# A change to a kernel

A Trainium2 kernel in raw Bass. Each change is traced through the code before it is run; then its result is given, and at the end why.

## The inputs

From the reference program:

~~~python
D_MODEL = 1024
BATCH = 1
SEQ = 256
DEPTH = 2
HEAD_DIM = 64
N_HEADS = D_MODEL // HEAD_DIM
ATTN_WIDTH = N_HEADS * HEAD_DIM
ATTN_SCALE = HEAD_DIM ** -0.5
N_MIXERS = 4
Q_BLOCK = 128
ROW_CHUNK = 128
REL_BUCKETS = 32
REL_MAX_DIST = 2048
DILATED_PAIRS = ((128, 1), (512, 4), (2048, 16))
SB_CLIP = 60.0
NSA_KV_HEADS = 4
NSA_GROUP = N_HEADS // NSA_KV_HEADS
NSA_KV_WIDTH = NSA_KV_HEADS * HEAD_DIM
NSA_CMP_LEN = 32
NSA_CMP_STRIDE = 16
NSA_CMP_HIDDEN = 256
NSA_SEL_BLOCK = 64
NSA_TOP_N = 16
NSA_WINDOW = 512
MOBA_BLOCK = 256
MOBA_TOP_K = 3
N_EXPERTS = 16
N_GROUPS = 4
EXPERTS_PER_GROUP = N_EXPERTS // N_GROUPS
MOE_TOP_K = 2
D_EXPERT = 256
MOE_BLOCK = 256
DEEPNORM_ALPHA = (2 * DEPTH) ** 0.25
DEEPNORM_BETA = (8 * DEPTH) ** -0.25
LN_EPS = 1e-5
NEG_INF = -1e30
FORCED_SCORE = 1e9
GROUP_HEADS = 4
GROUP_WIDTH = D_MODEL // N_GROUPS
HEAD_DIM_2 = GROUP_WIDTH // GROUP_HEADS
MIX_WIDTH = N_GROUPS * GROUP_WIDTH
CONV_WIDTH = 3
RWKV_DECAY_RANK = 64
RET_CHUNK = 128
def setup_inputs(seed=0):
    out = dict(first_inputs(seed))
    for name, value in second_inputs(seed + 1).items():
        if name != "x":
            out[name + "_2"] = value
    return out
def setup_inputs(seed=0):
    import zlib
    import numpy as np
    out = dict(_drawn_inputs(seed))
    spreads = {}
    factors = {'ffn1_norm_2': 3.624,
     'rwkv_w2_f_2': 8.0,
     'rwkv_w2_b_2': 8.0,
     'rwkv_a0_f_2': 4.785,
     'rwkv_a0_b_2': 4.973,
     'rwkv_a2_f_2': 4.368,
     'rwkv_a2_b_2': 4.38,
     'rwkv_k_k_2': 21.942,
     'rwkv_k_a_2': 5.891,
     'rwkv_lnx_g_2': 8.0,
     'rwkv_lnx_b_2': 30.454,
     'ret_gn_g_2': 7.527,
     'mla_q_a_norm_2': 8.0,
     'mla_kv_a_norm_2': 8.0,
     'ffn2_norm_2': 5.382,
     'final_norm_2': 8.29}
    for name, (base, spread) in spreads.items():
        noise = np.random.default_rng([zlib.crc32(name.encode()), seed]).standard_normal(out[name].shape)
        drawn = base * np.exp(spread * noise) if base else spread * noise
        out[name] = jnp.asarray(drawn.astype(out[name].dtype))
    for name, factor in factors.items():
        out[name] = (out[name] * factor).astype(out[name].dtype)
    return out
~~~

## The kernel

This version passes the check below. Parts that the changes do not touch are left out, as marked.

~~~python
from contextlib import ExitStack
import concourse.bass as bass
import numpy as np
from concourse import mybir
F32 = mybir.dt.float32
F32R = mybir.dt.float32r
I32 = mybir.dt.int32
U32 = mybir.dt.uint32
ALU = mybir.AluOpType
ACT = mybir.ActivationFunctionType
AX_X = mybir.AxisListType.X
P = 128
SEQ = 256
TILES = SEQ // P
D = 1024
KC = D // P
HD = 64
HEADS = 16
PAIRS = HEADS // 2
GROUPS = 3
# ... lines 21 to 26 left out
EUNIT = 2 * D
# ... lines 28 to 31 left out
SLOTS = 4
NEG = -1e30
SB_CLIP = 60.0
CH = 64
MIX_HEADS = 4
U_CHUNKS = 30
(U_CX, U_CB, U_CC, U_RQ, U_RK, U_RV, U_RG, U_QA, U_CKV, U_KR, U_R, U_K, U_V, U_WD, U_AD, U_GD) = (
    0, 2, 4, 6, 8, 10, 12, 14, 17, 18, 19, 21, 23, 25, 26, 27)
# ... lines 40 to 51 left out
def constants():
# ... lines 53 to 65 left out
    same = (r // HD) == (c // HD)
    out["ones_head"] = same * 1.0
    out["ones"] = np.ones((P, SEQ))
    out["sb_mask"] = (c > P - 1 - r) * 1.0
# ... lines 70 to 81 stand in the diff
    out["keep"] = np.tile(np.concatenate([t % CH != 0, t % CH != CH - 1])[None] * 1.0, (P, 1))
    inv_r = 10000.0 ** (-(np.arange(32, dtype=np.float32)) / np.float32(32))
    inv_m = 10000.0 ** (-(np.arange(16, dtype=np.float32)) / np.float32(16))
    out["inv"] = np.stack([np.tile(inv_r.astype(np.float32), 4), np.tile(inv_m.astype(np.float32), 8)], 1)
    out["eps"] = np.tile(np.array([[1e-5, 1e-6, 64e-5, 1.0, 0.0]]), (P, 1))
    dist = 255 - np.arange(3 * P)
# ... lines 88 to 94 left out
    half = lambda m: np.ascontiguousarray((m * 0x3F80).astype(np.uint16)).view(np.float32)
# ... lines 96 to 102 left out
    out["before"] = np.tile(lower4.reshape(1, 16), (P, 1))
# ... lines 104 to 107 left out
K_IOTA, K_SEL, K_ROW, K_TRI, K_ONE, K_GRP, N_PLACE = 0, 640, 656, 661, 725, 789, 795
def layout(inputs):
    f = {k: np.asarray(v) for k, v in inputs.items()}
    def rows(w):
# ... lines 112 to 190 left out
def build_kernel(nc, d, out):
    ctx = ExitStack()
    consts = constants()
    with ctx:
        def sb(name, shape, dt=F32):
            return ctx.enter_context(nc.sbuf_tensor(name, shape, dt))
        def sem(name):
            return ctx.enter_context(nc.semaphore(name))
        base = nc.sbuf_base + -nc.sbuf_base % 32
        def place(name, at, shape, dt=F32):
            return nc.alloc_sbuf_tensor_at(name, shape, dt, offset=base + 4 * at)
        n_tab = sum(consts[k].shape[1] for k in CONST_ORDER)
        plan, at = {}, 0
# ... lines 204 to 226 left out
        psum = ctx.enter_context(nc.psum_tensor("psum", [P, 8, 512], F32))
        rel_dram = nc.dram_tensor("rel_dram", [HEADS, GROUPS * 3 * P], F32, kind="Internal").ap()
        at, T = 0, {}
# ... lines 230 to 233 left out
        def carve(at, *shape):
            size = int(np.prod(shape))
            v = scratch[:, at:at + size]
            names = "abcd"[:len(shape)]
            if len(shape) == 1:
                return v
            return v.rearrange(f"p ({' '.join(names)}) -> p {' '.join(names)}",
                               **{n: s for n, s in zip(names[1:], shape[1:])})
# ... lines 242 to 323 left out
        def load_units(sp, units, n, floats, first_waits=None):
            r = sync_ring
            turns = n // SLOTS
            first = r.next
            lanes = [(first + k) % SLOTS for k in range(SLOTS)]
            def load(k, s, value, src):
                if not isinstance(value, int) or value > 0:
                    sp.wait_ge(ring_free[s], value)
                sp.dma_start(ring[:, s, 0:floats], src).then_inc(ring_full[s], 16)
# ... lines 333 to 339 left out
            if turns - start > 1:
                with sp.Fori(0, turns - start) as i:
                    for k, s in enumerate(lanes):
                        src = units[bass.ds(i * SLOTS + (start * SLOTS + k), 1)].rearrange("o p n -> (o p) n")
# ... lines 344 to 351 left out
        DIL_V = GROUPS
        def load_dilated(sp):
            for u in (0, DIL_V, 1, 2):
                src = d["dil_v"][0] if u == DIL_V else d["dil_qk"][0, u]
                sp.dma_start(ring[:, u, 0:unit_floats(u)], src).then_inc(ring_full[u], 16)
# ... lines 357 to 383 left out
        def act_split(j, i=0, floats=UNIT):
            s = (act_ring.next + j) % SLOTS
            nc.scalar.wait_ge(ring_full[s], i * 16 + 16 * (act_ring.count[s] + j // SLOTS + 1))
            nc.scalar.copy(ring_hi[:, s, 0:floats], ring[:, s, 0:floats]).then_inc(high_ready, 1)
# ... lines 388 to 400 left out
        def dve_add():
            nc.vector.wait_ge(acc_ready, dve_u.acc + 1)
            dve_u.acc += 1
            for t in range(TILES):
                nc.vector.tensor_tensor(x[:, t, :], x[:, t, :], acc[:, t, :], ALU.add).then_inc(acc_used, 1)
        def dve_norm(update, ln=False, rms=False, gain=None, turn=True, flip=False):
# ... lines 407 to 503 left out
        def pe_turn(rows, flip=False, counted=True, warm=0):
# ... lines 505 to 521 left out
                                last = nc.tensor.transpose(dst, src, T["ident"])
# ... lines 523 to 544 left out
        def pe_project_some(slots, units, first=True, last_units=True, ready=None, value=0):
# ... lines 546 to 561 left out
        def end_project(bank=0):
# ... lines 563 to 854 left out
                v.tensor_scalar(diag[:, t, :], T["ident"], slot[:, t:t + 1], None, ALU.mult)
# ... lines 856 to 1116 left out
            def body(p, par, more):
                qk = lambda g: more and project_qk(p + 1, g)
                vv = lambda t: more and project_v(p + 1, t)
                scores(p, 0, par); scores(p, 1, par); qk(0)
                turn_probs(p, 0, par); scores(p, 2, par); vv(0)
                weigh(p, 0, par); turn_probs(p, 1, par); vv(1)
                scores(p, 3, par); weigh(p, 1, par); turn_probs(p, 2, par); qk(1)
                weigh(p, 2, par); turn_probs(p, 3, par); qk(2); weigh(p, 3, par)
# ... lines 1125 to 1187 left out
            def body(p, par, more, more2):
                vv = lambda t: more and take_v(p + 1, t, 1 - par)
                biased_max(p, 0, par); biased_max(p, 1, par)
                normalise(p, 0, par); normalise(p, 1, par); more and split(p + 1, 1)
                biased_max(p, 2, par); vv(0); normalise(p, 2, par); vv(1)
                biased_max(p, 3, par); normalise(p, 3, par); more and split(p + 1, 2)
                if more2:
                    split(p + 2, 0)
                    split(p + 2, DIL_V)
                if not more:
                    dve_split(0, floats=2 * D)
                    dve_output(0)
                v.wait_ge(o_ready, p + 1)
                dst = oT[:, bass.ds(p, 1), :].rearrange("p o (t n) -> p (o t) n", t=TILES)
                v.tensor_copy(dst, psum[:, 7, 0:SEQ].rearrange("p (t n) -> p t n", t=TILES)[:, :, ::-1])\
                 .then_inc(o_copied, 1)
# ... lines 1204 to 1226 left out
        def act_dilated():
            act = nc.scalar
            def take_qk(p, g, par):
# ... lines 1230 to 1232 left out
                act.copy(qk_sb[:, par, g, SEQ:2 * SEQ], psum[:, 0, SEQ:2 * SEQ]).then_inc(qk_copied, 1)
# ... lines 1234 to 1238 left out
            def take_probs(p, u, par):
                a, t = divmod(u, 2)
                act.wait_ge(probsT_ready, 4 * p + u + 1)
                src = psum[:, 5:7, :].rearrange("p b c -> p (b c)")[:, 0:GROUPS * width(t)]
                act.copy(probsT[:, a, unit_cols(t)], src).then_inc(probsT_copied, 1)
            def split(p, u):
                n = unit_floats(u)
                act.wait_ge(ring_full[u], 16 * p + 16)
                act.copy(unit_hi(u), ring[:, u, 0:n]).then_inc(high_ready, 1)
            def body(p, par, more, more2):
                qk = lambda g: more and take_qk(p + 1, g, 1 - par)
                exps(p, 0, par); exps(p, 1, par); more and split(p + 1, 1); qk(0)
                take_probs(p, 0, par); exps(p, 2, par); take_probs(p, 1, par); more and split(p + 1, 2)
                exps(p, 3, par); take_probs(p, 2, par); more2 and split(p + 2, 0); qk(1)
                more2 and split(p + 2, DIL_V)
                if not more:
                    act_split(0, floats=2 * D)
                    act_output(0, v_copied, TILES * PAIRS)
                take_probs(p, 3, par)
                qk(2)
# ... lines 1259 to 1274 left out
        def pool_rows(n, rows=2):
# ... lines 1276 to 1279 left out
        def pool_bias():
            pool = nc.gpsimd
            pool.wait_ge(rel_stored, 16)
            def load(p, par):
                for a in range(2):
                    src = bass.AP(tensor=rel_dram.tensor, offset=p * (2 * GROUPS * 3 * P) + a * GROUPS * 3 * P,
# ... lines 1286 to 1294 left out
        def pe_sticks():
# ... lines 1296 to 1310 left out
            def project_v(p):
# ... lines 1312 to 1314 left out
                for t in range(TILES):
                    for k in range(KC):
                        tok, cols = slice(t * P, (t + 1) * P), slice(k * 384 + 2 * P, k * 384 + 3 * P)
# ... lines 1318 to 1321 left out
            def scores(p, a):
# ... lines 1323 to 1328 left out
                first = pe.matmul(psum[:, 2 + a, 0:P], q[:, 0:P], k[:, P:SEQ], start=True, stop=True)
                if a == 0:
                    first.then_inc(ring_free[slots[p % SLOTS][0]], 1)
# ... lines 1332 to 1422 left out
        def act_sticks():
            act = nc.scalar
            def take_qk(p, par):
                act.wait_ge(qk_ready, GROUPS * PAIRS + p + 1)
                act.copy(sb_qk[:, par, :], psum[:, 0, :]).then_inc(qk_copied, 1)
# ... lines 1428 to 1449 left out
            for p in range(PAIRS):
                if p + 1 < PAIRS:
                    logs(p + 1)
                for a in range(2):
                    act.wait_ge(probsT_ready, 4 * PAIRS + p * 2 + (a + 1))
                    act.copy(sb_aT[:, a, :], psum[:, 4 + a, 0:3 * P]).then_inc(probsT_copied, 1)
# ... lines 1456 to 1465 left out
        uT = carve(0, 28, SEQ)
        rope = carve(20736, 4, SEQ)
        B0 = 28 * SEQ
# ... lines 1469 to 1476 left out
        M0 = B0 + 7680
# ... lines 1478 to 1480 left out
        ml_t = carve(B0 + 2560, MIX_HEADS, SEQ)
        ml_kr = carve(B0, 2, SEQ)
        ml_v = carve(M0 + 3584, TILES, SEQ)
# ... lines 1484 to 1498 stand in the diff
        rw_S = rowf[:, 1024:1536].rearrange("p (d n) -> p d n", d=4)
        rw_G = rowf[:, 1536:2048].rearrange("p (d n) -> p d n", d=4)
        rw_ks = uT[:, 16:18, :]
        rw_U = uT[:, U_WD:U_WD + 2, :].rearrange("p c n -> p (c n)").rearrange("p (d n) -> p d n", d=4)
        rw_Sc = carve(18 * SEQ, 4, HD)
        rw_PC = place("rw_PC", plan["PC"], [P, 4, 4])[:]
        rw_om = place("rw_om", plan["om"], [P, 2])[:]
        pr_lw, pr_a = carve(B0, 4, SEQ), carve(B0 + 1024, 4, SEQ)
        pr_L, pr_E1 = carve(B0 + 2048, 4, SEQ), carve(B0 + 3072, 4, SEQ)
# ... lines 1508 to 1523 left out
        rw_mats, rw_masked, rw_N, rw_T0 = sem("rw_mats"), sem("rw_masked"), sem("rw_N"), sem("rw_T0")
        rw_Yr, rw_Yc, rw_ZT, rw_Tn = sem("rw_Yr"), sem("rw_Yc"), sem("rw_ZT"), sem("rw_Tn")
        rw_BKr, rw_BKc = sem("rw_BKr"), sem("rw_BKc")
        rw_Gr, rw_Gc_v, rw_Gc_a = sem("rw_Gr"), sem("rw_Gc_v"), sem("rw_Gc_a")
# ... lines 1528 to 1534 stand in the diff
            return buf.unsqueeze(1)
        def col(l, c, n=1):
            return vec[:, l, c:c + n]
# ... lines 1538 to 1569 left out
        def pe_inputs(l):
            pe = nc.tensor
            def body(i, units, first, slots):
                for u in range(units):
                    s, turn = slots[u]
                    pe.wait_ge(low_ready, 4 * i + (base + first // 3 + u + 1))
                    for c in range(3):
                        m = 3 * u + c
                        if first + m >= 28:
                            continue
                        if m >= 4:
                            pe.wait_ge((u_copied_v, u_copied_a)[m % 2], 6 * i + 14 * l + (first + m - 4) // 2 + 1)
                        for k in range(KC):
                            cols = slice(k * 384 + c * P, k * 384 + (c + 1) * P)
                            last = products(psum[:, m % 4, 0:SEQ], ring_hi[:, s, cols], ring_lo[:, s, cols],
                                            xT_hi[:, k, :], xT_lo[:, k, :], start=(k == 0), stop=(k == KC - 1))
                        last.then_inc(u_ready, 1)
                    pe.matmul(psum[0:1, 4, 0:1], zero[:, 0:1], zero[:, 0:1], start=True, stop=True)\
                      .then_inc(ring_free[s], 1)
                n = min(3 * units, 28 - first)
                pe.wait_ge(u_copied_v, 6 * i + 14 * l + (first + n) // 2)
                pe.wait_ge(u_copied_a, 6 * i + 14 * l + (first + n) // 2)
# ... lines 1592 to 1596 left out
        def take_inputs(engine, copy, odd, copied, split, l):
            def body(i, n, first):
                for m in range(odd, n, 2):
                    engine.wait_ge(u_ready, 12 * i + 28 * l + first + m + 1)
                    dst = uT[:, first + m, :] if isinstance(i, int) else \
                        uT[:, bass.ds(i * 12 + m, 1), :].rearrange("p o n -> p (o n)")
                    copy(dst, psum[:, m % 4, 0:SEQ]).then_inc(copied, 1)
                    if n == 12 and m + 2 >= m // 3 * 3 + 3:
                        split(m // 3 + 2, i)
# ... lines 1606 to 1631 left out
        def pe_retention(l):
# ... lines 1633 to 1648 left out
            for h in range(MIX_HEADS):
                c, a = divmod(h, 2)
                rows = slice(a * HD, (a + 1) * HD)
# ... lines 1652 to 1666 left out
        def dve_retention(l):
# ... lines 1668 to 1674 left out
            v.tensor_tensor(rt_r, rt_r, rt_t, ALU.add).then_inc(rt_roped, 1)
            for h in range(MIX_HEADS):
                v.wait_ge(rt_scores, MIX_HEADS * l + h + 1)
                for kt in range(TILES):
                    at = h * 3 * P + (1 - kt) * P
# ... lines 1680 to 1697 left out
        def act_retention(l):
# ... lines 1699 to 1703 left out
            act.copy(rt_v.rearrange("p t n -> p (t n)"), psum[:, 2, :]).then_inc(rt_v_copied, 1)
            act.activation(ml_n, uT[:, U_QA:U_QA + 4, :], ACT.Square).then_inc(ml_squared, 1)
# ... lines 1706 to 1716 left out
        def pe_latent(l):
# ... lines 1718 to 1721 left out
            for h in range(MIX_HEADS):
                dst = slice(h % 2 * SEQ, (h % 2 + 1) * SEQ)
# ... lines 1724 to 1758 left out
        def act_latent(l):
            act = nc.scalar
            act.wait_ge(ml_qkv, l + 1)
            act.copy(ml_q, psum[:, 4:6, :].rearrange("p b (h n) -> p (b h) n", h=2)).then_inc(ml_q_copied, 1)
# ... lines 1763 to 1769 left out
            for h in range(MIX_HEADS):
                act.wait_ge(ml_pT_ready, MIX_HEADS * l + h + 1)
                act.copy(ml_pT[:, h, :, :].rearrange("p k n -> p (k n)"), psum[:, h, :]).then_inc(ml_pT_copied, 1)
        def dve_latent(l):
# ... lines 1774 to 1788 left out
            v.tensor_tensor(ml_q[RR], ml_q[RR], ml_t[RR], ALU.add).then_inc(ml_roped, 1)
# ... lines 1790 to 1804 left out
            v.wait_ge(ml_o, l + 1)
            v.tensor_copy(oT[:, 4:6, :], psum[:, 4:6, 0:SEQ]).then_inc(ml_done, 1)
# ... lines 1807 to 1814 stand in the diff
            pe.matmul(psum[:, 6, :], T["ones_head"], pr_t[:, 0:2, :].rearrange("p c n -> p (c n)"),
                      start=True, stop=True).then_inc(rw_knorm, 1)
            pe.wait_ge(rw_act, l + 1)
            for dd in range(2):
                rows = slice(dd * HD, (dd + 1) * HD)
                for c in range(2):
                    dst = slice(c * SEQ, (c + 1) * SEQ)
# ... lines 1822 to 1836 left out
            for c in range(2):
                for t in range(TILES):
                    last = pe.transpose(psum[:, 2, t * SEQ + c * P:t * SEQ + (c + 1) * P],
                                        uT[:, U_V + c, t * P:(t + 1) * P], T["ident"])
            last.then_inc(rw_vr, 1)
            pe_project_some(slots, (1, 2), first=False)
            end_project(3)
            pe.wait_ge(rw_prep, l + 1)
# ... lines 1845 to 1892 stand in the diff
                        n = 4 * dp + 2 * t + w
# ... lines 1894 to 1958 stand in the diff
            pe.matmul(psum[:, 7, :], T["ones_head"], pr_t2.rearrange("p c n -> p (c n)"), start=True, stop=True)\
              .then_inc(rw_css, 1)
            pe_project_some(slots, (3,), ready=(rw_half, rw_done), value=l + 1)
            end_project()
        pr_t2 = rw_G.rearrange("p d n -> p (d n)").rearrange("p (c n) -> p c n", c=2)
        def act_rwkv(l):
# ... lines 1965 to 1968 left out
            act.activation(uT[:, U_GD, :], uT[:, U_GD, :], ACT.Sigmoid).then_inc(rw_act, 1)
# ... lines 1970 to 1974 left out
            for dd in range(2):
                for c in range(2):
                    dp, src = 2 * dd + c, slice(c * SEQ, (c + 1) * SEQ)
                    act.activation(pr_lw[:, dp, :], psum[:, dd, src], ACT.Sigmoid, bias=col(l, V_W0 + dp))
                    last = act.activation(pr_a[:, dp, :], psum[:, 2 + dd, src], ACT.Sigmoid, bias=col(l, V_A0 + dp))
            last.then_inc(rw_sig, 1)
            act.wait_ge(rw_gr, l + 1)
            act.copy(rw_g.rearrange("p c n -> p (c n)"), psum[:, 0, :])
            act.wait_ge(rw_vr, l + 1)
            act.copy(rw_v.rearrange("p t n -> p (t n)"), psum[:, 2, :])
            act.wait_ge(rw_L, l + 1)
# ... lines 1986 to 2008 stand in the diff
            act.activation(rw_kk, psum[:, 7, :].rearrange("p (c n) -> p c n", c=2), ACT.Sqrt, bias=eps["gn"],
                           scale=1.0 / HD).then_inc(rw_cdev, 1)
        def dve_rwkv(l):
# ... lines 2012 to 2021 stand in the diff
            v.reciprocal(pr_t[:, 2:4, :], pr_t[:, 2:4, :])
            v.drain()
            v.tensor_tensor(rw_kk, rw_kk, pr_t[:, 2:4, :], ALU.mult)
            v.tensor_scalar(rw_om, col(l, V_KA, 2), -1.0, 1.0, ALU.mult, ALU.add)
# ... lines 2026 to 2046 left out
            for dd in range(2):
                a = pr_a[:, 2 * dd:2 * dd + 2, :]
                v.tensor_tensor(a, a, rw_kk, ALU.mult)
            tiles = lambda buf: buf.rearrange("p (t n) -> p t n", t=TILES)
            v.wait_ge(rw_exps, 3 * l + 1)
            v.drain()
# ... lines 2053 to 2059 stand in the diff
            v.wait_ge(rw_exps, 3 * l + 3)
            for dp in range(4):
                v.scalar_tensor_tensor(out=rw_AR[:, dp, :, 0, :], in0=tiles(rw_kk[:, dp % 2, :]), scalar=-1.0,
# ... lines 2063 to 2129 stand in the diff
                                   op0=ALU.mult, op1=ALU.add).then_inc(rw_cent, 1)
            v.wait_ge(rw_rk_sum, l + 1)
            v.tensor_tensor(rw_ks, psum[:, 6, :].rearrange("p (c n) -> p c n", c=2), uT[:, U_V:U_V + 2, :], ALU.mult)
            v.wait_ge(rw_cdev, l + 1)
            for c in range(2):
                v.reciprocal(rw_kk[:, c, :], rw_kk[:, c, :])
                v.drain()
                v.scalar_tensor_tensor(out=rw_y[:, c, :], in0=rw_y[:, c, :], scalar=col(l, V_LG + c),
                                       in1=rw_kk[:, c, :], op0=ALU.mult, op1=ALU.mult)
                v.drain()
                v.scalar_tensor_tensor(out=rw_y[:, c, :], in0=rw_y[:, c, :], scalar=col(l, V_LB + c),
                                       in1=rw_ks[:, c, :], op0=ALU.add, op1=ALU.add)
                v.drain()
                v.tensor_tensor(oT[:, 6 + c, :], rw_y[:, c, :], rw_g[:, c, :], ALU.mult)\
                 .then_inc((rw_half, rw_done)[c], 1)
# ... lines 2145 to 2153 left out
        def pool_second_block():
# ... lines 2155 to 2157 left out
            for l in range(DEPTH):
                if l:
                    pool.wait_ge(rw_done, l)
                pool.dma_start(small[:], d["small_w"][l]).then_inc(small_loaded, 16)
            pool.wait_ge(rw_done, DEPTH)
# ... lines 2163 to 2201 left out
        def act_second_block():
            act_rope_tables()
            for l in range(DEPTH):
# ... lines 2205 to 2212 left out
                nc.scalar.wait_ge(rw_done, l + 1)
# ... lines 2214 to 2314 left out
~~~

## The check

Each version is built for the chip and then run in the instruction-level simulator with its race detector on. The run must end, and the outputs must be finite and agree with the reference within bounds. A version can fail by a data race, a semaphore race, a deadlock, NaN or inf, wrong values, a read of memory that it has not written, or a refusal by the build. The simulator fills memory that was never written with NaN and refuses most reads of bytes that still belong to an earlier tile. The race detector takes semaphore waits and drains, with what follows from them, as order. Queue order serves between TensorE's matmuls and transposes, except in the row-tile case below; on another engine it does not order a compute instruction's write after an earlier compute instruction's read, whatever the distance. It also counts as data races, when nothing orders them, two engines on one PSUM bank and 32-partition quadrant, reads included; two matmuls from different row tiles of one tiling mode into one bank and quadrant; and two Pool instructions in which different Q7 cores both read or both write the same 16 partitions, the cores being counted from each operand's start partition. A wait on an engine's compute instruction covers its earlier compute instructions. Most reads of SBUF or PSUM bytes last written under another tensor's name are refused, padding included.

## Change 1, to the kernel above

~~~diff
--- before.py
+++ after.py
@@ -70,12 +70,13 @@
     gamma = 1.0 - 2.0 ** (-5.0 - np.arange(MIX_HEADS))
     dist = np.abs(np.arange(3 * P)[None, :] - P - r)
     out["decay"] = np.concatenate([g ** dist / 8.0 for g in gamma], 1)
-    out["tri"] = np.concatenate([same * (r < c), same * (r <= c), same * (r > c), same * (r >= c)], 1)
+    rh, ch = r % HD, np.arange(HD)[None, :]
+    out["tri"] = np.concatenate([rh < ch, rh <= ch, rh > ch, rh >= ch], 1) * 1.0
     levels = []
     for lower in (True, False):
         for lv in range(6):
             b = 1 << lv
-            a, z = (r, c) if lower else (c, r)
+            a, z = (rh, ch) if lower else (ch, rh)
             levels.append(((a // (2 * b)) == (z // (2 * b))) & (a // b % 2 == 1) & (z // b % 2 == 0))
     out["levels"] = np.concatenate(levels, 1) * 1.0
     t = np.arange(SEQ)
@@ -1484,15 +1485,15 @@
         ml_p = carve(B0 + 4096, MIX_HEADS, TILES, SEQ)
         ml_pT = carve(B0 + 1536, MIX_HEADS, TILES, SEQ)
         ml_m = carve(B0 + 3584, 4, 8)
-        rw_mb = carve(B0, 16, 4 * P)
+        rw_mb = carve(B0, 16, 4 * HD)
         rw_AR = carve(B0 + 8192, 4, TILES, 2, P)
         rw_B, rw_K = carve(B0 + 10240, 4, SEQ), carve(B0 + 11264, 4, SEQ)
         rw_g = carve(B0 + 12288, 2, SEQ)
         rw_y = carve(B0 + 12800, 2, SEQ)
-        rw_T, rw_TT = carve(0, 16, P), carve(2048, 16, P)
+        rw_T, rw_TT = carve(0, 16, HD), carve(2048, 16, HD)
         xT = place("xT_free", plan["xT_hi"], [P, KC, SEQ])
-        rw_Y = xT[:].rearrange("p k n -> p (k n)").rearrange("p (i n) -> p i n", i=16)
-        rw_BK = xT[:].rearrange("p k n -> p (k n)").rearrange("p (d t w n) -> p d t w n", d=4, t=TILES, w=2)
+        rw_Y = xT[:].rearrange("p k n -> p (k n)")[:, 0:16 * HD].rearrange("p (i n) -> p i n", i=16)
+        rw_BK = carve(B0 + 6144, 2048).rearrange("p (d t w n) -> p d t w n", d=4, t=TILES, w=2)
         rowf = rowv[:].rearrange("p k n -> p (k n)")
         rw_v = rowf[:, 0:512].rearrange("p (t n) -> p t n", t=TILES)
         rw_kk = rowf[:, 512:1024].rearrange("p (c n) -> p c n", c=2)
@@ -1528,7 +1529,7 @@
         rw_Ur, rw_Uc_v, rw_Uc_a = sem("rw_Ur"), sem("rw_Uc_v"), sem("rw_Uc_a")
         rw_yr, rw_Sr, rw_Sn = sem("rw_yr"), sem("rw_Sr"), sem("rw_Sn")
         rw_cent, rw_csq, rw_css, rw_cdev = sem("rw_cent"), sem("rw_csq"), sem("rw_css"), sem("rw_cdev")
-        rw_done, rw_T0s = sem("rw_done"), sem("rw_T0s")
+        rw_done, rw_y_taken = sem("rw_done"), sem("rw_y_taken")
         rw_gr, rw_vr, rw_half, rw_rk, rw_rk_sum = sem("rw_gr"), sem("rw_vr"), sem("rw_half"), sem("rw_rk"), sem("rw_rk_sum")
         final_ready = sem("final_ready")
         def both(buf):
@@ -1807,8 +1808,15 @@
         def cell(s):
             return [(d, c4, c4 // 2, c4 % 2) for d, c4 in ((0, s), (1, 3 - s))]
         def index(a, dp, t):
-            return 8 * a + 2 * dp + t
-        PAIRED = [i + 8 * a for i in range(8) for a in range(2)]
+            return 8 * (dp // 2) + 4 * a + 2 * (dp % 2) + t
+        def half(o):
+            return slice(o * HD, (o + 1) * HD)
+        def tiles_of(dd):
+            return slice(8 * dd, 8 * dd + 8)
+        CORNERS = ((0, 0), (1, 1), (0, 1), (1, 0))
+        G_BANK = (0, 7)
+        U_BANK = (1, 5)
+        Y_BANK_RW = (2, 5)
         def pe_rwkv(l):
             pe = nc.tensor
             pe.wait_ge(rw_ksq, l + 1)
@@ -1845,48 +1853,23 @@
             for dd in range(2):
                 for j in range(4):
                     dp, t = 2 * dd + j // 2, j % 2
-                    for a in range(2):
-                        rows = slice(a * HD, (a + 1) * HD)
-                        last = pe.matmul(psum[:, 2 * a + dd, j * P:(j + 1) * P], rw_AR[rows, dp, t, 0, :],
-                                         rw_B[rows, dp, t * P:(t + 1) * P], start=True, stop=True)
-                        if j == 3:
-                            last.then_inc(rw_N, 1)
-            pe.wait_ge(rw_T0, 4 * l + 4)
-            for m in range(0, 16, 2):
-                if m >= 4:
-                    pe.wait_ge(rw_masked, 16 * l + m - 2)
-                dp, t = m // 2 // 2, m // 2 % 2
-                for n, src in enumerate((rw_B, rw_K)):
-                    for a in range(2):
-                        rows = slice(a * HD, (a + 1) * HD)
-                        last = pe.matmul(psum[:, (m + a) % 4, n * SEQ:(n + 1) * SEQ], src[rows, dp, t * P:(t + 1) * P],
-                                         rw_AR[rows, dp, t, :, :].rearrange("p w n -> p (w n)"), start=True, stop=True)
-                        if n == 1:
-                            last.then_inc(rw_mats, 1)
+                    for a, o in CORNERS:
+                        tok = slice(t * P + o * HD, t * P + (o + 1) * HD)
+                        last = pe.matmul(psum[half(o), 2 * dd + a, j * HD:(j + 1) * HD], rw_AR[half(a), dp, t, 0, half(o)],
+                                         rw_B[half(a), dp, tok], start=True, stop=True)
+                last.then_inc(rw_N, 1)
+            def mats(dp):
+                for t in range(TILES):
+                    for n, src in enumerate((rw_B, rw_K)):
+                        for a, o in CORNERS:
+                            tok, at = slice(t * P + o * HD, t * P + (o + 1) * HD), t * SEQ + n * P
+                            dst = psum[half(o), a + 2 * (dp % 2), at:at + P].rearrange("p (w n) -> p w n", w=2)
+                            last = pe.matmul(dst, src[half(a), dp, tok], rw_AR[half(a), dp, t, :, half(o)],
+                                             start=True, stop=True)
+                last.then_inc(rw_mats, 1)
+            pe.wait_ge(rw_T0, 2 * l + 2)
+            mats(0); mats(1)
             pe.wait_ge(acc_used, 2 * pe_u.acc)
-            for lv in range(1, 6):
-                for g in range(4):
-                    if g == 0 and lv == 1:
-                        pe.wait_ge(rw_T0s, l + 1)
-                    if lv > 1:
-                        pe.wait_ge(rw_Tn, 20 * l + 4 * (lv - 2) + g + 1)
-                    for j in range(4):
-                        i = 4 * g + j
-                        last = pe.matmul(psum[:, g, j * P:(j + 1) * P], rw_mb[:, i, 0:P], rw_T[:, i, :],
-                                         start=True, stop=True)
-                    last.then_inc(rw_Yr, 1)
-                for g in range(4):
-                    pe.wait_ge(rw_Yc, 20 * l + 4 * (lv - 1) + g + 1)
-                    for j in range(4 if lv < 5 else 0):
-                        i = 4 * g + j
-                        last = pe.matmul(psum[:, 4 + g, j * P:(j + 1) * P], rw_TT[:, i, :], rw_Y[:, i, :],
-                                         start=True, stop=True)
-                    for j in range(4):
-                        i = 4 * g + j
-                        last = pe.matmul(psum[:, g, j * P:(j + 1) * P], rw_Y[:, i, :], rw_TT[:, i, :],
-                                         start=True, stop=True)
-                    last.then_inc(rw_ZT, 1)
-            pe.wait_ge(rw_Tn, 20 * (l + 1))
             for dp in range(4):
                 for t in range(TILES):
                     for w, src in enumerate((rw_B, rw_K)):
@@ -1894,65 +1877,118 @@
                         last = pe.transpose(psum[:, 4 + n // 4, n % 4 * P:(n % 4 + 1) * P],
                                             src[:, dp, t * P:(t + 1) * P], T["ident"])
             last.then_inc(rw_BKr, 1)
-            for s in range(4):
-                if s == 0:
-                    pe.wait_ge(rw_BKc, l + 1)
+            for dp in range(2, 4):
+                pe.wait_ge(rw_masked, 8 * l + 2 * (dp - 1))
+                mats(dp)
+            pe.wait_ge(rw_BKc, l + 1)
+            def level(lv):
+                first, final = lv == 1, lv == 5
+                def one(dst_bank, left, right, dd, a, o, j):
+                    i = 8 * dd + 4 * a + j
+                    return pe.matmul(psum[half(o), dst_bank, j * HD:(j + 1) * HD], left[half(o), i, 0:HD],
+                                     right[half(o), i, 0:HD], start=True, stop=True)
+                for dd in range(2):
+                    if first:
+                        pe.wait_ge(rw_masked, 8 * l + 4 * (dd + 1))
+                    else:
+                        pe.wait_ge(rw_Tn, 20 * l + 4 * (lv - 2) + 2 * dd + 3)
+                    for order in (((0, 0), (1, 1)), ((0, 1), (1, 0))):
+                        for j in range(4):
+                            for a, o in order:
+                                last = one((4 if first else 0) + 2 * dd + a, rw_mb, rw_T, dd, a, o, j)
+                    last.then_inc(rw_Yr, 1)
+                for dd in range(2):
+                    pe.wait_ge(rw_Yc, 10 * l + 2 * (lv - 1) + dd + 1)
+                    pe.wait_ge(rw_Tn, 20 * l + (dd + 1 if first else 4 * (lv - 2) + 2 * dd + 4))
+                    if final:
+                        for order in (((0, 0), (1, 1)), ((0, 1), (1, 0))):
+                            for j in range(4):
+                                for a, o in order:
+                                    last = one(4 + 2 * dd + a, rw_Y, rw_TT, dd, a, o, j)
+                    else:
+                        for a in range(2):
+                            for j in range(4):
+                                one(2 * dd + a, rw_TT, rw_Y, dd, a, 0, j)
+                                last = one(4 + 2 * dd + a, rw_Y, rw_TT, dd, a, 1, j)
+                            for j in range(4):
+                                one(2 * dd + a, rw_TT, rw_Y, dd, a, 1, j)
+                                last = one(4 + 2 * dd + a, rw_Y, rw_TT, dd, a, 0, j)
+                    last.then_inc(rw_ZT, 1)
+            for lv in range(1, 6):
+                level(lv)
+            pe.wait_ge(rw_Tn, 20 * (l + 1))
+            def v_of(t, c, a):
+                return rw_v[:, t, c * P + a * HD:c * P + (a + 1) * HD]
+            def each(s, body):
+                for c in range(2):
+                    for n in range(2):
+                        for dd, c4, t, o in cell(s):
+                            last = body(dd, 2 * dd + c, c, n if dd == 0 else 1 - n, t, o)
+                return last
+            def g_at(dd, o, c, a):
+                return psum[half(o), G_BANK[dd], c * P + a * HD:c * P + (a + 1) * HD]
+            def u_at(dd, o, c, a):
+                return psum[half(o), U_BANK[dd], c * P + a * HD:c * P + (a + 1) * HD]
+            def s_at(dd, c, a):
+                return psum[half(a), 3 + dd, c * HD:(c + 1) * HD]
+            def y_at(dd, c, a):
+                return psum[half(a), Y_BANK_RW[dd], SEQ + c * HD:SEQ + (c + 1) * HD]
+            def g_values(s):
+                return each(s, lambda dd, dp, c, a, t, o: pe.matmul(
+                    g_at(dd, o, c, a), rw_mb[half(o), index(a, dp, t), 2 * HD:3 * HD], v_of(t, c, a)[half(o)],
+                    start=c == 0 and a == dd, stop=s == 0, skip_group_check=True))
+            def g_state(s):
+                return each(s, lambda dd, dp, c, a, t, o: pe.matmul(
+                    g_at(dd, o, c, a), rw_AR[:, dp, t, 0, half(o)], rw_S[:, dp, half(a)], start=False, stop=True,
+                    skip_group_check=True))
+            def s_values(s):
+                return each(s, lambda dd, dp, c, a, t, o: pe.matmul(
+                    s_at(dd, c, a), rw_BK[half(o), dp, t, 1, half(a)], v_of(t, c, a)[half(o)], start=c == 0, stop=False,
+                    skip_group_check=True))
+            def s_updates(s):
+                return each(s, lambda dd, dp, c, a, t, o: pe.matmul(
+                    s_at(dd, c, a), rw_BK[half(o), dp, t, 0, half(a)], rw_U[half(o), dp, half(a)], start=False, stop=True,
+                    skip_group_check=True))
+            def u_solve(s):
+                return each(s, lambda dd, dp, c, a, t, o: pe.matmul(
+                    u_at(dd, o, c, a), rw_TT[half(o), index(a, dp, t), :], rw_G[half(o), dp, half(a)],
+                    start=True, stop=True))
+            def y_state(s):
+                return each(s, lambda dd, dp, c, a, t, o: pe.matmul(
+                    y_at(dd, c, a), rw_S[:, dp, half(a)], rw_AR[:, dp, t, 1, half(o)], start=c == 0, stop=False,
+                    skip_group_check=True))
+            def y_rest(s):
+                each(s, lambda dd, dp, c, a, t, o: pe.matmul(
+                    y_at(dd, c, a), v_of(t, c, a)[half(o)], rw_mb[half(o), index(a, dp, t), 3 * HD:4 * HD],
+                    start=s == 0 and c == 0, stop=False, skip_group_check=True))
+                return each(s, lambda dd, dp, c, a, t, o: pe.matmul(
+                    y_at(dd, c, a), rw_U[half(o), dp, half(a)], rw_mb[half(o), index(a, dp, t), HD:2 * HD],
+                    start=False, stop=True, skip_group_check=True))
+            for step in range(4):
+                if step == 0:
                     pe.wait_ge(rw_rk, l + 1)
                     pe.matmul(psum[:, 6, :], T["ones_head"], rw_ks.rearrange("p c n -> p (c n)"),
                               start=True, stop=True).then_inc(rw_rk_sum, 1)
+                    g_values(step).then_inc(rw_Gr, 1)
                 else:
-                    pe.wait_ge(rw_Sn, 4 * l + s)
-                for dd, c4, t, o in cell(s):
-                    tok = slice(o * HD, (o + 1) * HD)
-                    for c in range(2):
-                        dp = 2 * dd + c
-                        for a in range(2):
-                            i, hv = index(a, dp, t), slice(a * HD, (a + 1) * HD)
-                            dst = psum[tok, 0, dp * P + a * HD:dp * P + (a + 1) * HD]
-                            pe.matmul(dst, rw_AR[:, dp, t, 0, tok], rw_S[:, dp, hv], start=True, stop=False)
-                            last = pe.matmul(dst, rw_mb[:, i, 2 * P + o * HD:2 * P + (o + 1) * HD],
-                                             rw_v[:, t, c * P + a * HD:c * P + (a + 1) * HD], start=False, stop=True)
-                last.then_inc(rw_Gr, 1)
-                pe.wait_ge(rw_Gc_v, 4 * l + s + 1)
-                pe.wait_ge(rw_Gc_a, 4 * l + s + 1)
-                for dd, c4, t, o in cell(s):
-                    tok = slice(o * HD, (o + 1) * HD)
-                    for c in range(2):
-                        dp = 2 * dd + c
-                        for a in range(2):
-                            i, hv = index(a, dp, t), slice(a * HD, (a + 1) * HD)
-                            last = pe.matmul(psum[tok, 1, dp * P + a * HD:dp * P + (a + 1) * HD],
-                                             rw_TT[:, i, tok], rw_G[:, dp, hv], start=True, stop=True)
-                last.then_inc(rw_Ur, 1)
-                pe.wait_ge(rw_Uc_v, 4 * l + s + 1)
-                pe.wait_ge(rw_Uc_a, 4 * l + s + 1)
-                if s < 3:
-                    for dd, c4, t, o in cell(s):
-                        tok = slice(o * HD, (o + 1) * HD)
-                        for c in range(2):
-                            dp = 2 * dd + c
-                            for a in range(2):
-                                hv = slice(a * HD, (a + 1) * HD)
-                                dst = psum[hv, 3 + dd, c * HD:(c + 1) * HD]
-                                pe.matmul(dst, rw_BK[tok, dp, t, 0, hv], rw_U[tok, dp, hv], start=True, stop=False)
-                                last = pe.matmul(dst, rw_BK[tok, dp, t, 1, hv],
-                                                 rw_v[tok, t, c * P + a * HD:c * P + (a + 1) * HD],
-                                                 start=False, stop=True)
-                    last.then_inc(rw_Sr, 1)
-                for dd, c4, t, o in cell(s):
-                    tok = slice(o * HD, (o + 1) * HD)
-                    for c in range(2):
-                        dp = 2 * dd + c
-                        for a in range(2):
-                            i, hv = index(a, dp, t), slice(a * HD, (a + 1) * HD)
-                            dst = psum[hv, 2, dp * HD:(dp + 1) * HD]
-                            pe.matmul(dst, rw_S[:, dp, hv], rw_AR[:, dp, t, 1, tok], start=True, stop=False)
-                            pe.matmul(dst, rw_U[:, dp, hv], rw_mb[:, i, P + o * HD:P + (o + 1) * HD],
-                                      start=False, stop=False)
-                            last = pe.matmul(dst, rw_v[:, t, c * P + a * HD:c * P + (a + 1) * HD],
-                                             rw_mb[:, i, 3 * P + o * HD:3 * P + (o + 1) * HD], start=False, stop=True)
-                last.then_inc(rw_yr, 1)
-            pe.wait_ge(rw_Sn, 4 * (l + 1))
+                    pe.wait_ge(rw_Sn, 3 * l + step)
+                    g_state(step).then_inc(rw_Gr, 1)
+                if step < 3:
+                    s_values(step)
+                pe.wait_ge(rw_Gc_v, 4 * l + step + 1)
+                pe.wait_ge(rw_Gc_a, 4 * l + step + 1)
+                u_solve(step).then_inc(rw_Ur, 1)
+                if step:
+                    pe.wait_ge(rw_y_taken, 4 * l + step)
+                    y_state(step)
+                pe.wait_ge(rw_Uc_v, 4 * l + step + 1)
+                pe.wait_ge(rw_Uc_a, 4 * l + step + 1)
+                if step < 3:
+                    s_updates(step).then_inc(rw_Sr, 1)
+                y_rest(step).then_inc(rw_yr, 1)
+                if step < 3:
+                    g_values(step + 1)
+            pe.wait_ge(rw_y_taken, 4 * (l + 1))
             pe.matmul(psum[:, 5, :], T["ones_head"], rw_y.rearrange("p c n -> p (c n)"), start=True, stop=True)\
               .then_inc(rw_css, 1)
             pe.wait_ge(rw_csq, l + 1)
@@ -1986,23 +2022,25 @@
             act.activation(pr_E1, pr_L, ACT.Exp).then_inc(rw_exps, 1)
             act.activation(pr_E2, pr_L, ACT.Exp, scale=-1.0).then_inc(rw_exps, 1)
             act.activation(pr_E3, pr_lw, ACT.Exp).then_inc(rw_exps, 1)
-            for lv in range(1, 6):
-                for g in range(4):
-                    act.wait_ge(rw_Yr, 20 * l + 4 * (lv - 1) + g + 1)
-                    if lv > 1:
-                        act.wait_ge(rw_ZT, 20 * l + 4 * (lv - 2) + g + 1)
-                    act.copy(rw_Y[:, 4 * g:4 * g + 4, :].rearrange("p i n -> p (i n)"), psum[:, g, :])\
-                       .then_inc(rw_Yc, 1)
             act.wait_ge(rw_BKr, l + 1)
             act.copy(rw_BK.rearrange("p d t w n -> p (d t w n)"), psum[:, 4:8, :].rearrange("p b n -> p (b n)"))\
                .then_inc(rw_BKc, 1)
+            for lv in range(1, 6):
+                for dd in range(2):
+                    act.wait_ge(rw_Yr, 10 * l + 2 * (lv - 1) + dd + 1)
+                    if lv > 1:
+                        act.wait_ge(rw_ZT, 10 * l + 2 * (lv - 2) + dd + 1)
+                    bank = (4 if lv == 1 else 0) + 2 * dd
+                    act.copy(rw_Y[:, tiles_of(dd), :].rearrange("p (b i) n -> p b (i n)", b=2),
+                             psum[:, bank:bank + 2, 0:SEQ]).then_inc(rw_Yc, 1)
             for s in range(4):
                 dd, c4, t, o = cell(s)[1]
-                tok = slice(o * HD, (o + 1) * HD)
                 act.wait_ge(rw_Gr, 4 * l + s + 1)
-                act.copy(rw_G[tok, 2:4, :].rearrange("p d n -> p (d n)"), psum[tok, 0, 2 * P:4 * P]).then_inc(rw_Gc_a, 1)
+                act.copy(rw_G[half(o), 2:4, :].rearrange("p d n -> p (d n)"), psum[half(o), G_BANK[1], 0:SEQ])\
+                   .then_inc(rw_Gc_a, 1)
                 act.wait_ge(rw_Ur, 4 * l + s + 1)
-                act.copy(rw_U[tok, 2:4, :].rearrange("p d n -> p (d n)"), psum[tok, 1, 2 * P:4 * P]).then_inc(rw_Uc_a, 1)
+                act.copy(rw_U[half(o), 2:4, :].rearrange("p d n -> p (d n)"), psum[half(o), U_BANK[1], 0:SEQ])\
+                   .then_inc(rw_Uc_a, 1)
             act.wait_ge(rw_cent, l + 1)
             act.activation(pr_t2, rw_y, ACT.Square).then_inc(rw_csq, 1)
             act.wait_ge(rw_css, 2 * l + 2)
@@ -2012,10 +2050,9 @@
             v = nc.vector
             HALF = float(np.exp(-0.5))
             v.memset(rw_S, 0.0)
-            v.memset(rw_Sc, 0.0)
-            ident = T["ident"].unsqueeze(1).broadcast_to([P, 16, P])
-            v.tensor_copy(rw_T, ident)
-            v.tensor_copy(rw_TT, ident)
+            ident = [T["ident"][:, half(o)].unsqueeze(1).broadcast_to([P, 16, HD]) for o in range(2)]
+            v.tensor_tensor(rw_T, ident[0], ident[1], ALU.add)
+            v.tensor_tensor(rw_TT, ident[0], ident[1], ALU.add)
             v.wait_ge(rw_kdev, l + 1)
             v.tensor_scalar(pr_t[:, 2:4, :], pr_t[:, 2:4, :], 1e-12, None, ALU.max)
             v.drain()
@@ -2053,7 +2090,7 @@
             for dp in range(4):
                 v.tensor_tensor(rw_AR[:, dp, :, 1, :], tiles(uT[:, U_R + dp % 2, :]), tiles(pr_E1[:, dp, :]), ALU.mult)
                 end = CH - 1 if dp < 2 else 0
-                v.tensor_copy(rw_PC[:, dp, :], pr_E1[:, dp, end::CH])
+                v.tensor_copy(rw_PC[:, dp, :] if dp < 2 else rw_PC[:, dp, ::-1], pr_E1[:, dp, end::CH])
             v.wait_ge(rw_exps, 3 * l + 2)
             v.tensor_tensor(rw_B, pr_a, pr_E2, ALU.mult)
             v.tensor_tensor(rw_K, pr_kd, pr_E2, ALU.mult)
@@ -2063,67 +2100,66 @@
                                        in1=tiles(pr_E3[:, dp, :]), op0=ALU.mult, op1=ALU.mult)
             v.drain()
             v.sem_inc(rw_prep, 1)
-            lower = lambda lv, low: T["levels"][:, ((0 if low else 6) + lv) * P:((0 if low else 6) + lv + 1) * P]\
-                .bitcast(U32).unsqueeze(1).broadcast_to([P, 4, P])
-            for n, g in enumerate((0, 2, 1, 3)):
-                v.wait_ge(rw_N, 4 * l + n + 1)
-                v.copy_predicated(rw_T[:, 4 * g:4 * g + 4, :], lower(0, g % 2 == 0),
-                                  psum[:, g, :].rearrange("p (i n) -> p i n", i=4)).then_inc(rw_T0, 1)
+            def lower(lv, low):
+                at = ((0 if low else 6) + lv) * HD
+                return T["levels"][:, at:at + HD].bitcast(U32).unsqueeze(1).unsqueeze(1).broadcast_to([P, 2, 4, HD])
+            def couple(buf, dd):
+                return buf[:, tiles_of(dd), 0:HD].rearrange("p (b i) n -> p b i n", b=2)
+            def banks(b):
+                return psum[:, b:b + 2, 0:SEQ].rearrange("p b (i n) -> p b i n", i=4)
+            for dd in range(2):
+                v.wait_ge(rw_N, 2 * l + dd + 1)
+                v.copy_predicated(couple(rw_T, dd), lower(0, dd == 0), banks(2 * dd)).then_inc(rw_T0, 1)
             dve_add()
-            for m, i in enumerate(PAIRED):
-                dd = i % 8 // 4
-                v.wait_ge(rw_mats, 16 * l + m + 1)
-                v.tensor_tensor(rw_mb[:, i, :].rearrange("p (w n) -> p w n", w=2),
-                                psum[:, m % 4, :].rearrange("p (w n) -> p w n", w=2),
-                                T["tri"][:, dd * SEQ:(dd + 1) * SEQ].unsqueeze(1).broadcast_to([P, 2, SEQ]), ALU.mult)\
+            for m in range(8):
+                dp, a = divmod(m, 2)
+                dd, i = dp // 2, index(a, dp, 0)
+                v.wait_ge(rw_mats, 4 * l + dp + 1)
+                v.tensor_tensor(rw_mb[:, i:i + 2, :].rearrange("p i (n w) -> p (i n) w", n=2),
+                                psum[:, a + 2 * (dp % 2), :].rearrange("p (q w) -> p q w", q=4),
+                                T["tri"][:, dd * P:(dd + 1) * P].unsqueeze(1).broadcast_to([P, 4, P]), ALU.mult)\
                  .then_inc(rw_masked, 1)
             v.drain()
-            for g in range(4):
-                v.copy_predicated(rw_TT[:, 4 * g:4 * g + 4, :], lower(0, g % 2 == 1), rw_mb[:, 4 * g:4 * g + 4, 0:P])
-            v.drain()
-            v.sem_inc(rw_T0s, 1)
+            for dd in range(2):
+                v.copy_predicated(couple(rw_TT, dd), lower(0, dd == 1), couple(rw_mb, dd)).then_inc(rw_Tn, 1)
             for c in range(2):
                 last = v.scalar_tensor_tensor(out=rw_ks[:, c, :], in0=rw_ks[:, c, :], scalar=col(l, V_RK + c),
                                               in1=uT[:, U_R + c, :], op0=ALU.mult, op1=ALU.mult)
             last.then_inc(rw_rk, 1)
             for lv in range(1, 6):
-                for g in range(4):
-                    v.wait_ge(rw_ZT, 20 * l + 4 * (lv - 1) + g + 1)
+                for dd in range(2):
+                    v.wait_ge(rw_ZT, 10 * l + 2 * (lv - 1) + dd + 1)
                     if lv < 5:
-                        v.copy_predicated(rw_T[:, 4 * g:4 * g + 4, :], lower(lv, g % 2 == 0),
-                                          psum[:, 4 + g, :].rearrange("p (i n) -> p i n", i=4))
-                    v.copy_predicated(rw_TT[:, 4 * g:4 * g + 4, :], lower(lv, g % 2 == 1),
-                                      psum[:, g, :].rearrange("p (i n) -> p i n", i=4)).then_inc(rw_Tn, 1)
+                        v.copy_predicated(couple(rw_T, dd), lower(lv, dd == 0), banks(2 * dd)).then_inc(rw_Tn, 1)
+                    v.copy_predicated(couple(rw_TT, dd), lower(lv, dd == 1), banks(4 + 2 * dd)).then_inc(rw_Tn, 1)
             for s in range(4):
                 dd, c4, t, o = cell(s)[0]
-                tok = slice(o * HD, (o + 1) * HD)
                 v.wait_ge(rw_Gr, 4 * l + s + 1)
-                v.tensor_copy(rw_G[tok, 0:2, :].rearrange("p d n -> p (d n)"), psum[tok, 0, 0:2 * P]).then_inc(rw_Gc_v, 1)
+                v.tensor_copy(rw_G[half(o), 0:2, :].rearrange("p d n -> p (d n)"), psum[half(o), G_BANK[0], 0:SEQ])\
+                 .then_inc(rw_Gc_v, 1)
                 v.wait_ge(rw_Ur, 4 * l + s + 1)
-                v.tensor_copy(rw_U[tok, 0:2, :].rearrange("p d n -> p (d n)"), psum[tok, 1, 0:2 * P]).then_inc(rw_Uc_v, 1)
+                v.tensor_copy(rw_U[half(o), 0:2, :].rearrange("p d n -> p (d n)"), psum[half(o), U_BANK[0], 0:SEQ])\
+                 .then_inc(rw_Uc_v, 1)
                 if s < 3:
                     v.wait_ge(rw_Sr, 3 * l + s + 1)
-                    for dd, c4, t, o in cell(s):
-                        sc = rw_Sc[:, 2 * dd:2 * dd + 2, :]
-                        v.tensor_tensor(sc, sc, psum[:, 3 + dd, 0:2 * HD].rearrange("p (c n) -> p c n", c=2), ALU.add)
+                    for a in range(2):
+                        v.tensor_tensor(rw_Sc[half(a)].rearrange("p (d c) n -> p d c n", d=2),
+                                        rw_S[half(a), :, half(a)].rearrange("p (d c) n -> p d c n", d=2),
+                                        psum[half(a), 3:5, 0:P].rearrange("p d (c n) -> p d c n", c=2), ALU.add)
                     v.drain()
-                    for dd, c4, t, o in cell(s):
-                        sc = rw_Sc[:, 2 * dd:2 * dd + 2, :]
-                        v.tensor_tensor(sc, sc, rw_PC[:, 2 * dd:2 * dd + 2, c4:c4 + 1].broadcast_to([P, 2, HD]), ALU.mult)
-                    v.drain()
+                    for a in range(2):
+                        last = v.tensor_tensor(rw_S[half(a), :, half(a)], rw_Sc[half(a)],
+                                               rw_PC[half(a), :, s:s + 1].broadcast_to([HD, 4, HD]), ALU.mult)
+                    last.then_inc(rw_Sn, 1)
                 v.wait_ge(rw_yr, 4 * l + s + 1)
-                if s < 3:
-                    for a in range(2):
-                        hv = slice(a * HD, (a + 1) * HD)
-                        v.tensor_copy(rw_S[hv, :, hv], rw_Sc[hv, :, :])
                 for dd, c4, t, o in cell(s):
                     dst = rw_y[:, :, c4 * CH:(c4 + 1) * CH]
-                    src = psum[:, 2, 2 * dd * HD:(2 * dd + 2) * HD].rearrange("p (c n) -> p c n", c=2)
+                    src = psum[:, Y_BANK_RW[dd], SEQ:SEQ + P].rearrange("p (c n) -> p c n", c=2)
                     if s < 2:
                         last = v.tensor_copy(dst, src)
                     else:
                         last = v.tensor_tensor(dst, dst, src, ALU.add)
-                last.then_inc(rw_Sn, 1)
+                last.then_inc(rw_y_taken, 1)
             v.wait_ge(rw_css, 2 * l + 1)
             flat = lambda b: b.rearrange("p c n -> p (c n)")
             v.scalar_tensor_tensor(out=flat(rw_y), in0=psum[:, 5, :], scalar=-1.0 / HD, in1=flat(rw_y),
~~~

### Trace

1. The hunks in order.
- Constants: `tri` becomes [P, 4·64] and `levels` [P, 12·64], both indexed by `r % HD`.
- Layout: `rw_mb` is 16×256 at B0. `rw_T` and `rw_TT` are 16×64. `rw_Y` is the first 1024 floats of `xT_free`. `rw_BK` moves to scratch at B0+6144, 2048 floats.
- Semaphore `rw_T0s` is replaced by `rw_y_taken`.
- Helpers: a new `index`, `half`, `tiles_of`, `CORNERS`, G banks (0,7), U banks (1,5), Y banks (2,5).
- `pe_rwkv`: 64×64 tiled matmuls for N, `mats`, `level`; earlier BK transposes; a rewritten four-step scan.
- `act_rwkv`: the BK copy comes first; Y copies span two banks; the G and U banks are new.
- `dve_rwkv`: identity by `add`, no `rw_Sc` memset, reversed `rw_PC` store, two-bank `copy_predicated`, new state update.

2. Space. `rw_mb` spans B0..B0+4096, `rw_BK` B0+6144..B0+8192, and `rw_AR` starts at B0+8192. These are disjoint. `rw_BK` lies inside the old `rw_mb` span of 8192 floats. Its write follows `rw_BKr`, which follows `pe.wait_ge(rw_prep, l + 1)`, and `rw_prep` is raised after `v.drain()`. The carves of `pr_E2`, `pr_E3` and `pr_kd` are left out.

3. Semaphore counts per layer, l=0.
- `rw_N` 2 and `rw_T0` 2; PE waits for 2.
- `rw_mats` 4. `rw_masked` 8; PE waits for 2, 4, then 4, 8.
- `rw_Yr`, `rw_Yc` and `rw_ZT` are 10 each.
- `rw_Tn` is 2 + 4·4 + 2 = 20, which matches `20 * (l + 1)`. Level 1 gives T0=3, TT0=4, T1=5, TT1=6. At lv=2 the first phase waits for 3 and 5, and the second phase for 4 and 6. At lv=5 the waits are 15, 17 and 16, 18, which are level 4's values.
- `rw_Sn` 3, `rw_y_taken` 4, `rw_Gr` 4, `rw_Sr` 3.

The counts agree. Each of these semaphores has one incrementing engine.

4. Row tiles in N and `mats`. The row tile is `half(a)` and the bank is `2 * dd + a` or `a + 2 * (dp % 2)`, so each bank sees one row tile. `mats(0)` follows `rw_T0 >= 2`, which covers the VectorE reads of banks 0–3. `mats(2)` rewrites banks 0 and 1 after `rw_masked >= 2` (m=0,1), and `mats(3)` rewrites banks 2 and 3 after 4. Both are ordered.

5. Levels. In `one`, the row tile and the output partitions are both `half(o)`, so a given bank and quadrant sees one row tile.
- Level 1 writes banks 4–7 after `pe.wait_ge(rw_BKc, l + 1)`.
- The second phase at lv=1, dd=0 writes banks 0, 1, 4 and 5 after `rw_Yc >= 1` (ScalarE has read 4 and 5) and `rw_Tn >= 1` (VectorE is past its masked reads).
- At lv=2 the first phase rewrites banks 0 and 1 after `rw_Tn >= 3`, the VectorE read of those banks. Banks 4 and 5 wait for 4.
- ScalarE rewrites `rw_Y` after `rw_ZT`.

These tile writes differ in tiling mode from the earlier full transposes. No unordered pair shows here.

6. Scan, step 0. `cell(0)` gives dd=0 with o=0 and dd=1 with o=1. In `each`, a = n for dd=0 and a = 1−n for dd=1.
- `g_values(0)` writes bank 0, partitions 0–63, and bank 7, partitions 64–127. It follows `rw_Tn >= 20`.
- `s_values(0)` writes bank 3 from row tile `half(0)` only and bank 4 from `half(1)` only.
- `u_solve(0)` writes bank 1, partitions 0–63, and bank 5, partitions 64–127, columns 0:256.
- `y_rest(0)` writes banks 2 and 5 at columns 256:384. For dd=1 the row tile is `half(1)`, the same as in `u_solve`. It follows `rw_Uc_a >= 1`, so ScalarE has finished with bank 5.

7. Does `s_values(1)` overwrite banks 3 and 4 from the other row tile without order? At step 1, dd=0 has o=1. PE first waits `rw_Sn >= 1`, raised after VectorE waited `rw_Sr >= 1` and read banks 3:5. That wait orders both the earlier matmuls and the read.

8. `g_values(1)` is issued at the end of step 0. It writes bank 0, partitions 64–127, while the step-0 copy read partitions 0–63, and that copy was already waited for through `rw_Gc_v`. `g_state` uses all 128 rows, a different tiling mode, so queue order serves. The start flag falls on c=0, a=dd, the first matmul into that bank, and later columns overwrite on clear bits.

9. Bank 5 is both `U_BANK[1]` and `Y_BANK_RW[1]`. Is `u_solve(1)` ordered after VectorE's read of the step-0 y result? VectorE's order in step 0 is:
- the state update, `last.then_inc(rw_Sn, 1)`;
- `v.wait_ge(rw_yr, 1)`;
- the copy of bank 2;
- the copy of `psum[:, 5, SEQ:SEQ + P]`, all 128 partitions, which raises `rw_y_taken`;
- in step 1, the wait on `rw_Gr >= 2` and the G copy `.then_inc(rw_Gc_v, 1)`.

PE waits `rw_Gc_v >= 2` before `u_solve(1)`. A wait on an engine's compute instruction covers its earlier compute instructions, so the bank-5 read is complete. That wait closes the question. It also orders `u_solve(1)` (row tile 0) after `y_rest(0)` (row tile 1), through `rw_yr`.

10. What touches bank 5 right after `u_solve(1)`? PE runs:
`u_solve(step).then_inc(rw_Ur, 1)`; `pe.wait_ge(rw_y_taken, 4 * l + step)`; `y_state(step)`; and only then `pe.wait_ge(rw_Uc_a, ...)`.
At step 1 the wait is `rw_y_taken >= 1`, already met by step 9. `y_state(1)` for dd=1 writes `psum[half(a), 5, SEQ + c * HD:...]` for a=1 and a=0, so all four quadrants of bank 5.
ScalarE meanwhile runs `act.wait_ge(rw_Ur, 2)` and copies `psum[half(o), U_BANK[1], 0:SEQ]`. `cell(1)[1]` has c4=2 and o=0, so it reads bank 5, partitions 0–63.
Both accesses follow `u_solve(1)`. No wait joins them: `rw_y_taken` comes from VectorE's step 0, and `rw_Uc_a >= 2` is waited after `y_state`. The columns are disjoint, 0:256 against 256:384. The Trainium skill, in "PSUM — Partial Sum Buffer", states that a different address in the same bank and quadrant still collides, and the check counts two engines on one bank and quadrant as a data race. `skip_group_check=True` adds no semaphore. The pair recurs at steps 2 and 3. For dd=0 the banks are 1 and 2, which are apart.

11. The remaining places.
- `y_state` reads `rw_S` before `s_updates` in the PE queue, and VectorE rewrites `rw_S` after `rw_Sr`, so that write is ordered.
- `rw_Sc` is written before it is read, with `v.drain()` between.
- The two SBUF inputs of the state update both start at `half(a)`.
- The `copy_predicated` operands have a partition dimension and three free dimensions; the Trainium skill does not say whether that instruction takes such a layout, so a build refusal stays possible.
- The `rw_PC` reversal gives index s = chunk 3−s for dp ≥ 2, which matches `cell`.

12. Forecast. The counts close and no cycle appears. The ScalarE read of bank 5 and the `y_state` write to bank 5 have no order on any schedule and first meet at step 1 of layer 0. A build refusal of the new `copy_predicated` shape would come earlier but is not shown by any printed line. The expected result is a data race on PSUM bank 5.

Verdict before the run: it fails with a data race (chance of passing: 9 in 100).

### Result

The version failed with a data race.

~~~text
PsumBankConflict: PSUM bank conflict (core 0): Activation READ(psum) and the earlier PE WRITE(psum) both use PSUM bank 5, partitions 0-31, and nothing orders them: the earlier instruction is PE instruction #7566 and engine Activation is only synchronized with PE instructions through #7558.
Prior Instruction I-8090 :  PE Matmult out=[dt.float32@psum_set+2880:[[4096, 64], [1, 64]]] in=[dt.float32@scratch_64_set+17280:[[22016, 128], [1, 64]], dt.float32@rowv_60_set+1408:[[2048, 128], [1, 64]]] start_tensor_calc=False stop_tensor_calc=False tile_size=(128, 64) tile_position=(0, 0) 
Current Instruction I-14781 : ACT TensorCopy wait:S[rw_Ur]>=2 out=[dt.float32@scratch_64_set+6656:[[22016, 64], [1, 256]]] in=[dt.float32@psum_set+2560:[[4096, 64], [1, 256]]]  update:S[rw_Uc_a]++1
~~~

## Trying a fix

Step 10 found it. The PE output at 2880 = 5·512 + 256 + 64 is `y_state(1)`, dd=1, c=1, a=0. The Activation read at 2560, 256 columns, waiting `rw_Ur` for 2, is the U copy. The wait for `rw_Uc_a` must precede `y_state`.

~~~diff
--- before.py
+++ after.py
@@ -1979,9 +1979,9 @@
                 pe.wait_ge(rw_Gc_a, 4 * l + step + 1)
                 u_solve(step).then_inc(rw_Ur, 1)
+                pe.wait_ge(rw_Uc_a, 4 * l + step + 1)
                 if step:
                     pe.wait_ge(rw_y_taken, 4 * l + step)
                     y_state(step)
                 pe.wait_ge(rw_Uc_v, 4 * l + step + 1)
-                pe.wait_ge(rw_Uc_a, 4 * l + step + 1)
                 if step < 3:
                     s_updates(step).then_inc(rw_Sr, 1)
~~~

Each `y_state` now follows ScalarE's U copy, at steps 1 to 3 of both layers. That copy needs only `rw_Ur`, raised before the wait, so no cycle forms and no count or space changes. The VectorE copy reads bank 1, apart from the Y banks, so its wait may stay. Wrong values or a later conflict that the first fault hid remain possible, since the run stopped in the scan; rereading the scan showed none. Chance of passing: 83 in 100.

The patched version passed the check.

The run confirms that the fault is gone and that no second one followed in the simulator; the patched version was not run on a chip. The patch cures it but gives up the overlap of `y_state` with ScalarE's U copy, for dd=0 in bank 2 as well, where only dd=1 needed the wait. The forecast's "needs only `rw_Ur`" leaves out ScalarE's earlier `rw_Gr` wait, which is already met there.

## Why change 1 failed

The message and the Trainium skill, "PSUM — Partial Sum Buffer", agree on the deciding rule: two engines on one bank and quadrant collide whatever the addresses. Before the change, U used bank 1 and y bank 2, and the y matmuls followed both `rw_Uc` waits.

A chip would be harmed when the two accesses overlap: that page reports `PSUM_COLLISION`, status 1004, and mostly wrong data for the reader (not run for this kernel).

The trace in hindsight. Step 10 decided it, and it holds.

The doubt of steps 11 and 12 about the `copy_predicated` operand shape is settled for the build: the version built and ran as far as the scan. Step 2 rested on the left-out carves of `pr_E2`, `pr_E3` and `pr_kd`. The remark in step 10 on what `skip_group_check=True` does rested on no printed line.

To carry over. When a change hoists matmuls above a wait or packs two results into one PSUM bank, list for each bank and quadrant which other engine may be reading or writing it while the matmul writes. Disjoint columns do not replace an order between the two accesses; a different bank or quadrant for one of them does.
